# A change to a kernel

A Trainium2 kernel in raw Bass for eight cores. Each change is traced through the code before it is run; then its result is given, and at the end why.

## The inputs

From the reference program:

~~~python
D_MODEL = 1024
BATCH = 1
SEQ = 1024
DEPTH = 1
DN_HEADS = 8
DN_HEAD_DIM = 128
DN_WIDTH = DN_HEADS * DN_HEAD_DIM
CONV_K = 4
CHUNK = 64
S5_WIDTH = D_MODEL // 2
S5_GROUP = 16
S5_GROUPS = S5_WIDTH // S5_GROUP
S5_STATE = 64
EPS = 1e-6
IN_COLS = 4 * DN_WIDTH + 2 * DN_HEADS + 2 * S5_WIDTH + 2 * D_MODEL
kernel_name = 'hybrid_deltanet_s5_adaln_block'
_drawn_inputs = setup_inputs
def setup_inputs(seed: int = 0) -> dict:
    key = jax.random.key(seed)
    ks = jax.random.split(key, 24)
    nrm = jax.random.normal
    L_, D_ = DEPTH, D_MODEL
    dt_dn = jnp.exp(jax.random.uniform(ks[4], (L_, DN_HEADS), minval=np.log(1e-3), maxval=np.log(1e-1)))
    lam_re = -0.5 + 0.01 * nrm(ks[8], (L_, S5_GROUPS, S5_STATE))
    lam_im = jnp.broadcast_to(np.pi * jnp.arange(S5_STATE, dtype=jnp.float32), (L_, S5_GROUPS, S5_STATE))
    return {
        'x': nrm(ks[0], (BATCH, SEQ, D_)),
        'c': nrm(ks[1], (BATCH, D_)),
        'w_ada': nrm(ks[2], (L_, D_, 3 * D_)) * (0.5 * D_ ** -0.5),
        'b_ada': 0.01 * nrm(ks[3], (L_, 3 * D_)),
        'w_in': nrm(ks[5], (L_, D_, IN_COLS)) * D_ ** -0.5,
        'dn_conv_w': nrm(ks[6], (L_, CONV_K, 3 * DN_WIDTH)) * CONV_K ** -0.5,
        'dn_a_log': jnp.log(jax.random.uniform(ks[7], (L_, DN_HEADS), minval=1.0, maxval=16.0)),
        'dn_dt_bias': dt_dn + jnp.log(-jnp.expm1(-dt_dn)),
        'dn_norm_w': 1.0 + 0.02 * nrm(ks[9], (L_, DN_HEAD_DIM)),
        'w_proj_a': nrm(ks[10], (L_, DN_WIDTH, D_)) * DN_WIDTH ** -0.5,
        's5_lambda_re': lam_re,
        's5_lambda_im': lam_im,
        's5_log_dt': jax.random.uniform(ks[11], (L_, S5_GROUPS), minval=np.log(1e-3), maxval=np.log(1e-1)),
        's5_b_re': nrm(ks[12], (L_, S5_GROUPS, S5_STATE, S5_GROUP)) * (2 * S5_GROUP) ** -0.5,
        's5_b_im': nrm(ks[13], (L_, S5_GROUPS, S5_STATE, S5_GROUP)) * (2 * S5_GROUP) ** -0.5,
        's5_c_re': nrm(ks[14], (L_, S5_GROUPS, S5_GROUP, S5_STATE)) * S5_STATE ** -0.5,
        's5_c_im': nrm(ks[15], (L_, S5_GROUPS, S5_GROUP, S5_STATE)) * S5_STATE ** -0.5,
        's5_d': nrm(ks[16], (L_, S5_WIDTH)),
        's5_glu_w': nrm(ks[17], (L_, S5_WIDTH, S5_WIDTH)) * S5_WIDTH ** -0.5,
        's5_glu_b': 0.01 * nrm(ks[18], (L_, S5_WIDTH)),
        'w_proj_b': nrm(ks[19], (L_, S5_WIDTH, D_)) * S5_WIDTH ** -0.5,
        'w_out': nrm(ks[20], (L_, D_, D_)) * D_ ** -0.5,
        'final_norm_w': 1.0 + 0.02 * nrm(ks[21], (D_,)),
    }
def setup_inputs(seed=0):
    import zlib
    import numpy as np
    out = dict(_drawn_inputs(seed))
    spreads = {}
    factors = {'b_ada': 8.0,
     'dn_norm_w': 22.071,
     's5_lambda_re': 64.0,
     's5_lambda_im': 43.816,
     's5_log_dt': 54.088,
     's5_b_re': 54.088,
     's5_b_im': 62.424,
     's5_c_re': 54.032,
     's5_c_im': 60.472,
     's5_glu_b': 64.0,
     'final_norm_w': 7.864,
     's5_glu_w': 3.725}
    for name, (base, spread) in spreads.items():
        noise = np.random.default_rng([zlib.crc32(name.encode()), seed]).standard_normal(out[name].shape)
        drawn = base * np.exp(spread * noise) if base else spread * noise
        out[name] = __import__('jax').numpy.asarray(drawn.astype(out[name].dtype))
    for name, factor in factors.items():
        out[name] = (out[name] * factor).astype(out[name].dtype)
    return out
~~~

## The kernel

This version passes the check below. Parts that the changes do not touch are left out, as marked.

~~~python
from contextlib import ExitStack
import concourse.bass as bass
from concourse import mybir
CORES = 8
P = 128
D = 1024
T = 1024
OWN = T // CORES
HEADS, HD = 8, 128
KT = D // P
NT = T // P
HALF = T // 2
# ... lines 13 to 16 left out
CG = P // GI
STEP = 8
NCH = T // STEP
# ... lines 20 to 22 left out
CW = 512
SUB = 16
LEVELS = (None, 16, 32, 64)
NL = len(LEVELS)
NM = NL - 1
NQ, GT = 2, NT // 2
# ... lines 29 to 35 stand in the diff
OWN_TILES = CW * KT // D
OWN_BLOCKS = ["z0", "z1", "ga0", "ga1", "gb0", "gb1"]
# ... lines 38 to 41 left out
def tile_of_turn(t):
    return TILE_DN + 3 * min(t, HEADS) + OWN_TILES * len([n for n in OWN_TURN if n < t])
# ... lines 44 to 50 left out
RW, RS = 3, 3
RL = 7
TILES_S5B = range(TILE_GLU + 1, TILE_DN)
TILE_LAST = tile_of_turn(TURNS - 1)
TILES_LAST = range(TILE_LAST + RW, TILE_LAST + RW + 11)
TILES_TAIL = range(TILE_OUT, NTILES)
LO_ON_DVE = set(range(TILE_GLU + 3, TILE_DN + 2, 2)) | {TILE_GLU} | set(range(TILE_LAST + 4, TILE_OUT, 2)) | set(range(TILE_OUT + 3, NTILES, 2))
F32, F32R = mybir.dt.float32, mybir.dt.float32r
# ... lines 59 to 65 stand in the diff
            return lambda name, shape, dt=F32: c.enter_context(nc.sbuf_tensor(name, shape, dt))
        def sem(name):
            return ctx.enter_context(nc.semaphore(name))
        sb = sb_in(ctx)
        cst = sb("cst", [P, NCONST, P])
# ... lines 71 to 73 left out
        cols = sb("cols", [P, HEADS, NCOL, NT])
        hH = sb("hH", [P, KT, T], F32R)
        hL = sb("hL", [P, KT, T], F32R)
        ps = ctx.enter_context(nc.psum_tensor("ps", [P, 8, 512], F32))
        ident = cst[:, IDENT, :]
# ... lines 79 to 84 stand in the diff
                    return raw_more[tiles][t - tiles[0]]
            return raw[:, t % RW, :]
# ... lines 87 to 96 left out
        def split_hi(act, t):
            act.wait_ge(w_landed[t % RL], 16 * (t // RL + 1))
            if t >= RS:
                act.wait_ge(w_used, t - RS + 1)
            act.activation(wH[:, t % RS, :], raw_of(t), ACT.Copy).then_inc(w_hi, 1)
        def split_lo(eng, t):
            eng.wait_ge(w_hi, t + 1)
            ins = eng.tensor_tensor(wL[:, t % RS, :], raw_of(t), wH[:, t % RS, :].bitcast(F32), ALU.subtract)
# ... lines 105 to 234 left out
        with ExitStack() as c1:
# ... lines 236 to 256 left out
            def h_lo(eng, k):
                eng.wait_ge(hH_done, k + 1)
                ins = eng.tensor_tensor(hL[:, k, :], xT[:, k, :], hH[:, k, :].bitcast(F32), ALU.subtract)
# ... lines 260 to 272 left out
            dgw, tmp, w1, ksb = (ada_place[:, n * CG * P:(n + 1) * CG * P].rearrange("p (g c) -> p g c", g=CG) for n in range(4))
# ... lines 274 to 286 left out
            W = HEADS * NT
# ... lines 288 to 293 left out
            flat = lambda t: t.rearrange("p g c -> p (g c)")
# ... lines 295 to 298 left out
            tab4 = [flat(tmp[:, :, :])[:, n * 512:n * 512 + GROUPS * STEP].rearrange("p (g c) -> p g c", g=GROUPS) for n in range(2)]
# ... lines 300 to 302 left out
            names = ("s5tab", "s5_rev", "un_done", "ug_full", "ug_done", "w_ready", "wT_full", "w1_done", "X_full",
                     "own_done", "pre_done", "J_full", "state", "p_done", "K_full", "ksb_done", "ksb_d", "dg_zero", "y_full",
                     "yo_done", "ba_in", "baH_done", "baL_done", "ba_full", "ba_copied", "J_copied", "ba_t", "ba_nat", "col_act", "col_dve", "col_pe")
            (s5tab, s5_rev, un_done, ug_full, ug_done, w_ready, wT_full, w1_done, X_full, own_done, pre_done, J_full, state,
             p_done, K_full, ksb_done, ksb_d, dg_zero, y_full, yo_done, ba_in, baH_done, baL_done, ba_full, ba_copied, J_copied, ba_t, ba_nat,
             col_act, col_dve, col_pe) = (sem(n) for n in names)
# ... lines 309 to 314 stand in the diff
            v4 = lambda t: t[:, :, :].rearrange("p g (k i) -> p g k i", i=GI)
            wt2 = s5c[:, :, :, :].rearrange("p a g i -> p (a g i)").rearrange("p (g c) -> p g c", g=CG)
            Bb = lambda c, i: s5b[:, c, g8(i), :].unsqueeze(2).to_broadcast([P, CG, STEP, GI])
            Av = lambda t, i: t[:, :, g8(i)].rearrange("p k g -> p g k").unsqueeze(3).to_broadcast([P, CG, STEP, GI])
# ... lines 319 to 322 left out
            def output_powers(eng, i, step, pt):
                C = lambda c, n: s5c[:, c, g8(i), :].unsqueeze(2).to_broadcast([P, CG, n, GI])
# ... lines 325 to 330 left out
            with nc.Block() as block:
                @block.sync
                def _(sp):
# ... lines 334 to 371 left out
                    for i in range(CT):
                        sp.wait_ge(yo_done, 2 * i + 2)
                        sp.dma_start(y_dram.rearrange("(c j) x -> c j x", j=STEP)[:, :, i * P:(i + 1) * P],
# ... lines 375 to 380 stand in the diff
                    act.dma_start(bada[:, :], a["bada"]).then_inc(small_in, 16)
                    def evict_x(n):
# ... lines 383 to 385 left out
                        act.activation(xT[:, :, n * P:(n + 1) * P], ps[:, 2 * (n % 2):2 * (n % 2) + 2, :].rearrange("p a (k t) -> p (a k) t", k=4),
                                       ACT.Copy).then_inc(xT_done, 1)
# ... lines 388 to 445 left out
                    act.activation(cols[:, :, C_BETA, :], ba[:, :, 0:HEADS].rearrange("p n h -> p h n"), ACT.Tanh, scale=0.5).then_inc(col_act, 1)
                    act.wait_ge(col_dve, 1)
                    act.activation(az, az, ACT.Exp, scale=-1.0).then_inc(col_act, 1)
                    act.wait_ge(col_act, 3)
                    act.activation(az, az, ACT.Ln, bias=1.0).then_inc(col_act, 1)
                    for i in range(CT):
# ... lines 452 to 454 left out
                        for n in range(2):
                            act.activation(yo[i % NY][:, :, 4 * n:4 * n + 4, :].rearrange("c j g i -> c g j i"),
                                           ps[0:OC, 4 + 2 * (i % 2) + n, :].rearrange("c (g j i) -> c g j i", g=4, j=STEP), ACT.Copy).then_inc(yo_done, 1)
                        if i == 1:
                            split_hi(act, TILE_LATE)
# ... lines 460 to 465 stand in the diff
                    pool.wait_ge(rstd_done, 1)
# ... lines 467 to 514 left out
                def _(pe):
# ... lines 516 to 628 left out
                    pe.matmul(ps[:, 3, :], cst[:, JSWAP, :], flat(t2), start=True, stop=True).then_inc(J_full, 1)
                    pe.wait_ge(state, 10)
                    for i in range(CT):
# ... lines 632 to 634 left out
                        if i == COL_AFTER:
                            pe.wait_ge(col_dve, 3)
# ... lines 637 to 643 stand in the diff
                        dve.wait_ge(sq_done, n + 1)
                        dve.tensor_scalar(ss[:, n:n + 1], ss[:, n:n + 1], 1.0 / D, EPS, ALU.mult, ALU.add).then_inc(ms_done, 1)
                        dve.wait_ge(rstd_done, n + 2)
                        dve.tensor_scalar(xr[:, n % RX, :], xr[:, n % RX, :], rstd[:, n:n + 1], None, ALU.mult).then_inc(xn_done, 1)
                    def column_block(f):
                        m, half = ADA[f]
                        dve.wait_ge(ada_used, 2 * f + 2)
                        dve.tensor_tensor(pick[:, :, :], ps[:, 4 + f % 2, :].rearrange("p (q d) -> p q d", q=4),
                                          cst[:, IDENT:IDENT + 1, :].to_broadcast([P, 4, P]), ALU.mult).then_inc(ada_out, 1)
# ... lines 653 to 761 left out
                    for i in range(CT):
# ... lines 763 to 766 left out
                        X = ps[:, 2:4, :].rearrange("p a (g c) -> p (a g) c", g=4)
# ... lines 768 to 798 left out
                    dve.tensor_tensor(z, ba[:, :, HEADS:2 * HEADS].rearrange("p n h -> p h n"),
                                      dtb.unsqueeze(2).to_broadcast([P, HEADS, NT]), ALU.add).then_inc(ba_nat, 1)
                    dve.wait_ge(ba_nat, 2)
                    dve.scalar_tensor_tensor(fl(az), fl(z), -1.0, fl(z), ALU.mult, ALU.max).then_inc(col_dve, 1)
                    dve.wait_ge(col_act, 4)
                    dve.scalar_tensor_tensor(fl(az), fl(z), 0.0, fl(az), ALU.max, ALU.add).then_inc(col_dve, 1)
# ... lines 805 to 817 stand in the diff
        tstack = ExitStack()
        yb = sb_in(tstack)("yb", [P, D])
# ... lines 820 to 971 left out
        with ExitStack() as c5:
            s5 = sb_in(c5)
# ... lines 974 to 980 left out
            dec7 = [s5(f"dec7{n}", [P, P]) for n in range(2)]
            kn = [s5(f"kn{n}", [P, NT, P]) for n in range(2)]
            Y = [s5(f"Y{n}", [P, NT, P]) for n in range(2)]
            vb, N_, X, mb, rg = (s5(n, [P, NT, P]) for n in ("vb", "Nm", "X", "mb", "rg"))
            R = s5("R", [P, NT, P // 2])
            pick16 = s5("pick16", [P, SUB - 1, P])
            eye16 = s5("eye16", [P, SUB])
            cw = s5("cw", [P, HEADS, 3 * CONV_K])
            csc = s5("csc", [P, 2, 6, NT])
            mh = s5("mh", [P, NT])
            ssk = s5("ssk", [P, 2, NT])
            st = s5("state_", [P, P])
            rb = s5("rb", [P, P])
# ... lines 994 to 999 stand in the diff
            X16, T16, N16 = (R[:, :, n * SUB:(n + 1) * SUB] for n in range(3))
# ... lines 1001 to 1008 stand in the diff
            conv_th = {s: sem("conv_th_" + s) for s in "qkv"}
            conv_ready = {s: sem("conv_ready_" + s) for s in "qkv"}
            acc_free = [sem("acc_free0"), sem("acc_free1")]
            a_full, a_free = [sem("a_full0"), sem("a_full1")], [sem("a_free0"), sem("a_free1")]
            r_full, r_done = [sem("r_full0"), sem("r_full1")], [sem("r_done0"), sem("r_done1")]
# ... lines 1014 to 1024 stand in the diff
                fills += [OWN_BLOCKS[n] for n in blocks_of_turn(t)]
# ... lines 1026 to 1030 left out
            quad = lambda tile, g: tile[:, GT * g:GT * g + GT, :]
            odd = lambda tile, n0, n1, b: tile[:, n0:n1, :].rearrange("p n (q two b) -> p n q two b", two=2, b=b)[:, :, :, 1, :]
            bank4 = lambda b: ps[:, b, :].rearrange("p (n d) -> p n d", n=GT)
            lev_r = lambda g: ps[:, LB + g, 0:GT * P // 2].rearrange("p (n d) -> p n d", n=GT)
            lev_y = lambda g: ps[:, LB + g, GT * P // 2:GT * P].rearrange("p (n d) -> p n d", n=GT)
            KS, AP, ST, QS = (ps[:, CB, n * P:(n + 1) * P] for n in range(4))
            KQ, O2, QQ = ps[:, SB, 0:P], ps[:, SB, P:2 * P], ps[:, SB, 2 * P:2 * P + 1]
            col = lambda h, c, n: cols[:, h, c, n:n + 1]
            chunk = lambda tile, n: tile[:, n * P:(n + 1) * P]
            UNITS_HEAD = 40
# ... lines 1041 to 1046 stand in the diff
                return slot + 1 if t < HEADS else -(-units_of(t) * (slot + 1) // SLOTS)
            def own_tiles_after(t, slot):
# ... lines 1049 to 1091 left out
            def units(pe, t, u0, u1):
                own0 = UNITS_HEAD if t < HEADS else 0
                for u in range(u0, min(u1, units_of(t))):
                    if u >= own0 + KT * len(blocks_of_turn(t)):
                        projection_unit(pe, u - own0 - KT * len(blocks_of_turn(t)))
                    elif u >= own0:
# ... lines 1098 to 1100 left out
            with nc.Block() as block:
                @block.sync
                def _(sp):
                    sp.dma_start(cw[:, :, :], a["conv"]).then_inc(S["cw_in"], 16)
# ... lines 1105 to 1113 stand in the diff
                            for g in range(NQ):
                                sp.wait_ge(y_lev[g], (NL - 1) * HEADS)
                        elif t == TILES_LAST[6]:
                            for g in range(NQ):
                                sp.wait_ge(a_full[g], a_no(HEADS - 1, ST_NV) + 1)
                        elif t == TILES_LAST[8]:
                            sp.wait_ge(S["o_done"], HEADS - 1)
                        load_w(sp, t)
                @block.tensor
                def _(pe):
                    def fill_a(h, stage, g):
                        if a_no(h, stage):
                            pe.wait_ge(a_free[g], a_no(h, stage))
                        return ps[:, AB + g, :]
                    def transposes(h, stage, g, src):
                        bank = fill_a(h, stage, g)
                        for n in range(GT):
                            tr = pe.transpose(bank[:, n * P:(n + 1) * P], src(GT * g + n), ident)
                        tr.then_inc(a_full[g], 1)
                    def keys(h):
# ... lines 1134 to 1148 stand in the diff
                            for n in range(GT):
                                c = chunk(kc[h % 3], GT * g + n)
                                mm = pe.matmul(bank[:, n * P:(n + 1) * P], c, c, start=True, stop=True)
                            mm.then_inc(a_full[g], 1)
                    def substitution(h, i):
                        pe.wait_ge(S["sub_done"], SUB_STEPS * h + 1 + 2 * i)
                        if i == 0 and not h:
                            pe.wait_ge(S["cw_in"], 64)
                        if i == 0 and h >= 2:
                            pe.wait_ge(S["o_done"], h - 1)
                        pe.matmul(ps[:, SB, 0:NT * (i + 1)], pick16[:, i, :], X16[:, :, 0:i + 1], start=True, stop=True).then_inc(S["sub_full"], 1)
                    def first_level(h):
                        for g in range(NQ):
                            pe.wait_ge(x_done[g], h + 1)
                            transposes(h, ST_M1, g, lambda n: X[:, n, :])
                    def level_r(h, l):
                        b = LEVELS[l]
                        for g in range(NQ):
                            if l < NM:
# ... lines 1168 to 1174 stand in the diff
                                c = GT * g + n
                                if l < NM:
                                    mm = pe.matmul(lev_r(g)[:, n, :], mb[:, c, :], odd(Y[h % 2], c, c + 1, b)[:, 0, :, :], start=True, stop=True)
                                else:
                                    mm = pe.matmul(lev_r(g)[0:b, n, :], N_[b:P, c, 0:b], Y[h % 2][b:P, c, b:P], start=True, stop=True)
                            mm.then_inc(r_full[g], 1)
                    def level_y(h, l):
                        for g in range(NQ):
                            pe.wait_ge(r_done[g], (NL - 1) * h + l)
                            if l >= 2:
                                pe.wait_ge(a_free[g], a_no(h, ST_X1) + l - 1)
# ... lines 1186 to 1197 left out
                    def chain(h, c):
# ... lines 1199 to 1209 left out
                        elif part == 1:
# ... lines 1211 to 1213 left out
                            if n:
                                pe.wait_ge(S["rb_done"], (NT - 1) * h + n)
                            elif h:
                                pe.wait_ge(S["o1_done"], h)
                            pe.matmul(AP, Y[h % 2][:, n, :], vb[:, n, :] if n == 0 else rb[:, :], start=True, stop=True).then_inc(S["ap_full"], 1)
                        else:
                            pe.wait_ge(S["xs_done"], NT * h + n + 1)
                            if n < LAST:
                                pe.matmul(ST, kn[h % 2][:, n, :], xs[:, :], start=True, stop=True).then_inc(S["st_full"], 1)
                            else:
                                pe.matmul(QS, qc[:, :], st[:, :], start=True, stop=True).then_inc(S["kq_full"], 1)
                    def own_attention(h):
                        pe.wait_ge(S["at_done"], h + 1)
                        pe.matmul(O2, attnT[:, :], xs[:, :], start=True, stop=True).then_inc(S["o2_full"], 1)
# ... lines 1228 to 1235 stand in the diff
                            gram(t)
                            units(pe, t, 38, units_of(t))
                            continue
                        for s in range(SLOTS):
                            if b < HEADS:
                                if s < SUB - 1:
                                    substitution(b, s)
                                elif s == SUB:
                                    first_level(b)
                                elif s >= SLOT_LEVEL:
                                    (level_r, level_y)[(s - SLOT_LEVEL) % 2](b, (s - SLOT_LEVEL) // 2 + 1)
                            units(pe, t, units_after(t, s - 1), units_after(t, s))
                            if c >= 0:
# ... lines 1249 to 1256 stand in the diff
                                pe.wait_ge(S["on_done"], g + 3)
                                for k in range(GT * g, min(GT * g + GT, HEADS - 1)):
                                    tr = pe.transpose(ps[:, AB + g, k % GT * P:(k % GT + 1) * P], Oall[:, k, :], ident)
                                tr.then_inc(S["turned"], 1)
                        u = units_after(t, SLOTS - 1)
                        if t < HEADS:
# ... lines 1263 to 1269 stand in the diff
                            own_attention(c)
                        if b < HEADS:
# ... lines 1272 to 1274 left out
                def _(act):
                    def evict(h, s, half):
# ... lines 1277 to 1279 left out
                        else:
                            act.wait_ge(w_used, tile_of_turn(h) + "kqv".index(s) + 1)
# ... lines 1282 to 1289 left out
                        bank = acc_bank(name)
# ... lines 1291 to 1298 left out
                    def tanh(h, s):
                        act.wait_ge(conv_step[s], 3 * h + 3)
                        if s == "q":
                            act.activation(cin["q"][:, 0:OWN], acc_q[:, :], ACT.Tanh, scale=0.5).then_inc(conv_th[s], 1)
                        else:
                            acc = kc[h % 3] if s == "k" else vc
                            act.activation(cin[s][:, CONV_K - 1:], acc[:, :], ACT.Tanh, scale=0.5).then_inc(conv_th[s], 1)
                    def keys(h):
                        for g in range(NQ):
                            act.wait_ge(a_full[g], a_no(h, ST_NK) + 1)
                            if g == 0 and h >= 2:
                                act.wait_ge(S["st_full"], (NT - 1) * (h - 1))
                                act.wait_ge(S["c_dve"], 3 * (h - 1))
                            act.activation(quad(kn[h % 2], g), bank4(AB + g), ACT.Copy)
                            if h:
                                act.wait_ge(r_full[g], (NL - 1) * h)
                            for n in range(GT):
# ... lines 1316 to 1332 stand in the diff
                        half = int(name[-1])
                        if name[0] == "z":
                            act.activation(zraw[:, half * CW:(half + 1) * CW], acc_bank(name), ACT.Copy)
                            dst = ztan[:, half * CW:(half + 1) * CW]
                        else:
                            c0 = ("ga", "gb").index(name[:2]) * D + half * CW
                            if c0 >= D:
                                act.wait_ge(S["o_done"], HEADS - 1)
                            dst = gtan[:, c0:c0 + CW]
                        act.activation(dst, acc_bank(name), ACT.Tanh, scale=0.5).then_inc(acc_free[fill_no[name] % 2], 1)
# ... lines 1343 to 1347 left out
                    def scaled(h, n):
                        act.wait_ge(S["ap_full"], NT * h + n + 1)
                        if n < LAST:
                            act.activation(xs[:, :], AP, ACT.Copy, scale=col(h, C_ES, n)).then_inc(S["xs_done"], 1)
                        else:
                            act.activation(xs[:, :], AP, ACT.Copy).then_inc(S["xs_done"], 1)
                    def level_r(h, l):
                        for g in range(NQ):
                            act.wait_ge(r_full[g], (NL - 1) * h + l)
                            r = P if l < NM else LEVELS[l]
                            act.activation(quad(R, g)[0:r], lev_r(g)[0:r], ACT.Copy).then_inc(r_done[g], 1)
                    def level_x(h, l):
                        for g in range(NQ):
                            act.wait_ge(a_full[g], a_no(h, ST_X1) + l)
                            act.activation(quad(X, g), bank4(AB + g), ACT.Copy).then_inc(a_free[g], 1)
                    act.wait_ge(S["cw_in"], 64)
                    for t in range(TURNS):
# ... lines 1365 to 1373 stand in the diff
                            evict(t, "q", 0)
                            split_hi(act, tile + 4)
# ... lines 1376 to 1379 left out
                            for n in blocks_of_turn(t):
                                for u in range(OWN_TILES):
                                    split_hi(act, tile_of_own(n) + u + 2)
                                own(n)
                            continue
                        for s in range(SLOTS):
                            l, second = (s - SLOT_LEVEL) // 2 + 1, (s - SLOT_LEVEL) % 2
                            if b < HEADS and s >= SLOT_LEVEL and not second:
                                level_r(b, l)
                            if c >= 0 and (s + 1) % 3 == 1:
# ... lines 1390 to 1399 stand in the diff
                                elif s == SUB - 1:
                                    evict(t, "k", 1)
                                    split_hi(act, tile + 2)
                            else:
                                own_split(t, own_tiles_after(t, s - 1) if s else 0, own_tiles_after(t, s))
                            if c >= 1 and s == 0:
                                act.wait_ge(S["o_done"], c)
                                act.activation(sqj[:, :], Oall[:, c - 1, :], ACT.Square, accum_out=sso[:, c - 1:c]).then_inc(S["so_done"], 1)
                            if t == TURNS - 1 and s in (7, 8):
# ... lines 1409 to 1411 left out
                                act.activation(oT[0][:, GT * g:GT * g + n, :], bank4(AB + g)[:, 0:n, :], ACT.Copy).then_inc(S["turned_hi"], 1)
# ... lines 1413 to 1425 left out
                        if c >= 0:
                            act.wait_ge(S["kq_full"], 2 * c + 2)
                            act.activation(o1s[:, :], QS, ACT.Copy, scale=col(c, C_EG, LAST)).then_inc(S["o1_done"], 1)
                        if t < HEADS:
                            own_decay(t)
                            split_hi(act, tile + 3)
# ... lines 1432 to 1434 left out
                            split_hi(act, tile + 4)
                        else:
                            assert t < TURNS - 1 or own_tiles_after(t, SLOTS - 1) == TILE_OUT - tile - 2
                            if t == HEADS:
                                own(blocks_of_turn(t)[-1])
# ... lines 1440 to 1452 stand in the diff
                                pool.wait_ge(a_free[g], a_no(h, ST_KK) + 1)
                                if h:
                                    pool.wait_ge(r_full[g], (NL - 1) * h)
                            elif l == 1:
                                pool.wait_ge(S["n16_done"], NQ * h + g + 1)
                            else:
                                pool.wait_ge(r_full[g], (NL - 1) * h + l - 1)
                            tt(quad(mb, g), quad(N_, g), cst[:, LEVEL0 + l:LEVEL0 + l + 1, :].to_broadcast([P, GT, P]), ALU.mult).then_inc(S["mb_done"], 1)
                    def scalings(h):
                        if h >= 2:
                            pool.wait_ge(S["rb_done"], (NT - 1) * (h - 1))
                        c = lambda n: csc[:, h % 2, n, :]
                        pool.wait_ge(S["c_dve"], 3 * h + 1)
                        tt(c(RK), c(SSE), mh[:, :], ALU.pow).then_inc(S["c_pool"], 1)
                        pool.wait_ge(S["c_dve"], 3 * h + 3)
                        tt(c(C2), c(C3), cols[:, h, C_EG, :], ALU.mult).then_inc(S["c_pool"], 1)
                        pool.wait_ge(S["c_pool"], 3 * h + 2)
                        tt(c(C1), cols[:, h, C_HB, :], c(RK), ALU.mult).then_inc(S["c_pool"], 1)
                    def own_decay(h):
                        pool.wait_ge(S["dt_act"], h + 1)
                        tt(dec7[h % 2][:, :], dec7[h % 2][:, :], cst[:, LE, :], ALU.mult).then_inc(S["dt_done"], 1)
                    def query_squares(h):
                        pool.wait_ge(conv_ready["q"], h + 1)
                        if h:
                            pool.wait_ge(S["o2_full"], h)
                        tt(qsq[:, :], qc[:, :], qc[:, :], ALU.mult).then_inc(S["qsq_done"], 1)
                    pool.memset(mh[:, :], -0.5).then_inc(S["const"], 1)
                    pool.wait_ge(S["const"], 1)
                    for t in range(TURNS):
# ... lines 1482 to 1488 stand in the diff
                            split_lo(pool, tile + 4)
                            scalings(t)
                            level(t, 0)
                            for n in blocks_of_turn(t):
                                for u in range(OWN_TILES):
# ... lines 1494 to 1500 stand in the diff
                            level(t, 0)
                            scalings(t)
                            own_decay(t)
# ... lines 1504 to 1527 left out
                def _(dve):
# ... lines 1529 to 1551 left out
                    def scalings(h):
                        dve.wait_ge(a_free[1], a_no(h, ST_NK) + 1)
                        if h >= 2:
                            dve.wait_ge(S["c_pool"], 3 * (h - 1))
                        c = lambda n: csc[:, h % 2, n, :]
                        dve.tensor_scalar(c(SSE), ssk[:, h % 2, :], 4 * EPS, None, ALU.add).then_inc(S["c_dve"], 1)
                        dve.wait_ge(S["c_dve"], 3 * h + 1)
                        dve.reciprocal(c(RK2), c(SSE)).then_inc(S["c_dve"], 1)
                        dve.wait_ge(S["c_dve"], 3 * h + 2)
                        tt(c(C3), cols[:, h, C_NB, :], c(RK2), ALU.mult).then_inc(S["c_dve"], 1)
# ... lines 1562 to 1570 stand in the diff
                        dve.wait_ge(S["mb_done"], NQ * NM * h + g + 1)
                        dve.tensor_reduce(quad(N16, g), quad(mb, g).rearrange("p n (q i) -> p n i q", i=SUB), AX, ALU.add).then_inc(S["n16_done"], 1)
                    def blocks_inverse(h):
                        dve.wait_ge(S["n16_done"], NQ * (h + 1))
                        dve.tensor_copy(X16[:, :, :], eye16[:, :].unsqueeze(1).to_broadcast([P, NT, SUB])).then_inc(S["sub_done"], 1)
                    def substitution(h, i):
# ... lines 1577 to 1580 left out
                        tt(T16[:, :, 0:i + 1], row, N16[:, :, i:i + 1].to_broadcast([P, NT, i + 1]), ALU.mult).then_inc(S["sub_done"], 1)
# ... lines 1582 to 1590 left out
                    def level_y(h, l):
                        for g in range(NQ):
                            dve.wait_ge(y_lev[g], (NL - 1) * h + l)
                            dve.wait_ge(a_free[g], a_no(h, ST_M1) + 1)
                            if l > 1:
                                dve.wait_ge(y_done[g], (NL - 1) * h + l - 1)
                            r = P if l < NM else LEVELS[l]
                            yv = quad(Y[h % 2], g).rearrange("p n (q two b) -> p (n q) two b", two=2, b=LEVELS[l])[0:r, :, 1, :]
                            tt(yv, yv, lev_y(g).rearrange("p n (q b) -> p (n q) b", b=LEVELS[l])[0:r], ALU.add).then_inc(y_done[g], 1)
                    def chain(h, c):
                        n, part = c // 3, c % 3
                        if part == 0:
                            dve.wait_ge(S["ks_full"], (NT - 1) * h + n)
                            dve.wait_ge(a_free[n // GT], a_no(h, ST_NV) + 1)
# ... lines 1605 to 1611 stand in the diff
                            dve.wait_ge(S["st_full"], (NT - 1) * h + n + 1)
                            if n == 0:
                                if h:
                                    dve.wait_ge(S["kq_full"], 2 * h)
                                dve.tensor_copy(st[:, :], ST).then_inc(S["s_done"], 1)
                            else:
                                dve.wait_ge(S["s_done"], (NT - 1) * h + n)
                                dve.scalar_tensor_tensor(st[:, :], st[:, :], col(h, C_EGL, n), ST, ALU.mult, ALU.add).then_inc(S["s_done"], 1)
                    def done_heads(s):
# ... lines 1621 to 1630 left out
                        elif s in (4, 5):
                            dve.wait_ge(S["ro_done"], 1)
                            dve.wait_ge(S["on_done"], 2)
                            for k in range(GT * (s - 4), min(GT * (s - 3), heads)):
                                ins = dve.scalar_tensor_tensor(Oall[:, k, :], Oall[:, k, :], ro[:, k:k + 1], zraw[:, k * HD:(k + 1) * HD],
# ... lines 1636 to 1722 left out
        with ExitStack() as c7:
# ... lines 1724 to 1741 left out
            bank4 = lambda b: ps[:, b, :].rearrange("p (n d) -> p n d", n=KT // 2)
            LH = HEADS - 1
            half = lambda n: slice(n * CW, (n + 1) * CW)
            quad = lambda t, n: t[:, n * KT // 2:(n + 1) * KT // 2, :]
            with nc.Block() as block:
# ... lines 1747 to 1754 left out
                def _(pe):
# ... lines 1756 to 1763 left out
                    for n in range(2):
                        pe.wait_ge(Z["mg_done"], 2 * n + 2)
                        for k in range(KT // 2):
                            col = n * CW + k * P
# ... lines 1768 to 1841 left out
def _layout(i):
# ... lines 1843 to 1863 left out
    col = lambda v: v.reshape(-1, P).T
# ... lines 1865 to 1867 left out
    cst = [p_ == f_, p_ <= f_, p_ > f_, p_ >= 0 * f_, 1.0 * (p_ == f_ + PS) - 1.0 * (p_ + PS == f_)]
# ... lines 1869 to 1896 left out
    for core in range(CORES):
# ... lines 1898 to 1904 left out
def kernel(**inputs):
# ... lines 1906 to 1908 left out
    nc = _bacc.Bacc("TRN2", target_bir_lowering=False, num_devices=1)
    maps = _layout(inputs)
# ... lines 1911 to 1916 stand in the diff
~~~

## The check

Each version is built for the chip and then run in the instruction-level simulator with its race detector on. The run must end, and the outputs must be finite and agree with the reference within bounds. A version can fail by a data race, a semaphore race, a deadlock, NaN or inf, wrong values, a read of memory that it has not written, or a refusal by the build. The simulator fills memory that was never written with NaN and refuses most reads of bytes that still belong to an earlier tile.

## Change 1, to the kernel above

~~~diff
--- before.py
+++ after.py
@@ -29,7 +29,7 @@
 SHIFT, SCALE, GATE = range(3)
 IDENT, LE, GT_, ONES, JSWAP, BLOCKS, LEVEL0 = range(7)
 NCONST = LEVEL0 + NL
-C_G, C_BETA, C_EG, C_ES, C_EGL, C_NB, C_HB = range(7)
+C_NG, C_BETA, C_EG, C_ES, C_EGL, C_NB, C_HB = range(7)
 NCOL = 7
 TILE_U, TILE_ZB, TILE_GLU, TILE_PB = 0, 4, 8, 10
 TILE_DN = 14
@@ -59,7 +59,7 @@
 ACT = mybir.ActivationFunctionType
 ALU = mybir.AluOpType
 AX = mybir.AxisListType.X
-def build_program(nc, a, out, y_dram):
+def build_program(nc, a, out, y_dram, g_dram):
     ctx = ExitStack()
     with ctx:
         def sb_in(c):
@@ -79,6 +79,7 @@
         w_landed = [sem(f"w_landed{n}") for n in range(RL)]
         w_hi, w_lo, w_lo_dve, w_used = sem("w_hi"), sem("w_lo"), sem("w_lo_dve"), sem("w_used")
         raw_more = {}
+        g_stored = sem("g_stored")
         def raw_of(t):
             for tiles in (TILES_S5B, TILES_LAST, TILES_TAIL):
                 if t in tiles:
@@ -309,6 +310,7 @@
             TILE_LATE = TILE_ZB + RW - 1
             taps_at = [ksb, raw_of(TILE_LATE).rearrange("p (g c) -> p g c", g=CG)]
             NK = len(taps_at)
+            g_rows = ksb[0:W, 0, :]
             dg_in = [sem(f"dg_in{n}") for n in range(NK)]
             y_stored = [sem(f"y_stored{n}") for n in range(NY)]
             g8 = lambda i: slice(i * CG, (i + 1) * CG)
@@ -375,6 +377,7 @@
                                      yo[i % NY].rearrange("c j g i -> c j (g i)")).then_inc(y_stored[i % NY], 16)
                     for n in range(NY):
                         sp.wait_ge(y_stored[n], 16 * CT // NY)
+                    sp.wait_ge(g_stored, 16)
                 @block.scalar
                 def _(act):
                     act.dma_start(cT[:, :], a["cT"]).then_inc(small_in, 16)
@@ -460,6 +463,9 @@
                         if i == COL_AFTER:
                             act.wait_ge(col_pe, 1)
                             act.activation(ex3.rearrange("p a b -> p (a b)"), ps[:, 3, 0:3 * HEADS * NT], ACT.Exp).then_inc(col_act, 1)
+                            act.activation(g_rows, ps[0:W, 3, 3 * W:3 * W + P], ACT.Copy).then_inc(col_act, 1)
+                            act.wait_ge(col_act, 6)
+                            act.dma_start(g_dram, g_rows).then_inc(g_stored, 16)
                 @block.gpsimd
                 def _(pool):
                     pool.memset(mhalf[:, :], -0.5).then_inc(rstd_done, 1)
@@ -637,7 +643,8 @@
                             gg = g.rearrange("p h n -> p (h n)")
                             pe.matmul(ps[:, 3, 0:W], cst[:, LE, :], gg, start=True, stop=True)
                             pe.matmul(ps[:, 3, W:2 * W], cst[:, GT_, :], gg, start=True, stop=True)
-                            pe.matmul(ps[:, 3, 2 * W:3 * W], cst[:, ONES, :], gg, start=True, stop=True).then_inc(col_pe, 1)
+                            pe.matmul(ps[:, 3, 2 * W:3 * W], cst[:, ONES, :], gg, start=True, stop=True)
+                            pe.matmul(ps[0:W, 3, 3 * W:3 * W + P], gg, cst[:, LE, :], start=True, stop=True).then_inc(col_pe, 1)
                 @block.vector
                 def _(dve):
                     def normalise(n):
@@ -805,13 +812,13 @@
                     dve.wait_ge(col_dve, 2)
                     dve.scalar_tensor_tensor(g, az, -1.0,
                                              ea.unsqueeze(2).to_broadcast([P, HEADS, NT]), ALU.mult, ALU.mult).then_inc(col_dve, 1)
-                    dve.wait_ge(col_dve, 3)
-                    dve.tensor_copy(cols[:, :, C_G, :], g).then_inc(col_dve, 1)
                     dve.tensor_scalar(cols[:, :, C_BETA, :], cols[:, :, C_BETA, :], 1.0, 0.5, ALU.add, ALU.mult).then_inc(col_dve, 1)
-                    dve.wait_ge(col_dve, 5)
+                    dve.wait_ge(col_dve, 4)
                     dve.tensor_scalar(cols[:, :, C_HB, :], cols[:, :, C_BETA, :], 0.5, None, ALU.mult).then_inc(col_dve, 1)
                     dve.tensor_scalar(cols[:, :, C_NB, :], cols[:, :, C_BETA, :], -1.0, None, ALU.mult).then_inc(col_dve, 1)
-                    dve.wait_ge(col_act, 5)
+                    dve.wait_ge(col_act, 6)
+                    g_cols = ps[:, 3, 0:W].rearrange("p (h n) -> p h n", n=NT)
+                    dve.tensor_scalar(cols[:, :, C_NG, :], g_cols, -1.0, None, ALU.mult).then_inc(col_dve, 1)
                     for n, c in enumerate((C_EG, C_ES, C_EGL)):
                         dve.tensor_copy(cols[:, :, c, :], ex3[:, n, :].rearrange("p (h n) -> p h n", n=NT)).then_inc(col_dve, 1)
         gstack.close()
@@ -994,6 +1001,7 @@
             xs = s5("xs", [P, P])
             o1s = s5("o1s", [P, P])
             sqj = s5("sqj", [P, P])
+            og = s5("og", [P, P])
             flat = lambda t: t[:, :, :].rearrange("p n d -> p (n d)")
             raw_more[TILES_LAST] = [flat(rg), kc[2][:, :], cin["k"][:, 0:D], flat(N_), flat(X), flat(mb), vc[:, :], cin["v"][:, 0:D],
                                     flat(Y[0]), flat(kn[0]), kc[0][:, :]]
@@ -1001,8 +1009,8 @@
             attnT = qsq
             SSE, RK, RK2, C1, C3, C2 = range(6)
             SOFF = {"q": 0, "k": CONV_K, "v": 2 * CONV_K}
-            names = ("cw_in", "halo", "const", "rg_done", "mb_done", "c_dve", "c_pool", "ks_full", "rb_done", "ap_full", "xs_done", "st_full",
-                     "s_done", "kq_full", "at_done", "o1_done", "o2_full", "o_done", "dt_full", "dt_act", "dt_done",
+            names = ("cw_in", "halo", "const", "rg_in", "rg_done", "mb_done", "c_dve", "c_pool", "ks_full", "rb_done", "ap_full", "xs_done", "st_full",
+                     "s_done", "kq_full", "at_done", "o1_done", "o2_full", "o_done", "dt_act", "dt_done",
                      "qsq_done", "half_full", "n16_done", "sub_full", "sub_done", "so_done", "den_done", "ro_done", "on_done", "turned", "turned_hi", "turned_lo")
             S = {n: sem("dn_" + n) for n in names}
             conv_step = {s: sem("conv_step_" + s) for s in "qkv"}
@@ -1014,11 +1022,11 @@
             y_lev, y_done = [sem("y_lev0"), sem("y_lev1")], [sem("y_done0"), sem("y_done1")]
             x_done = [sem("x_done0"), sem("x_done1")]
             AB, LB, SB, CB = 2, 4, 6, 7
-            ST_D, ST_NK, ST_KK, ST_M1, ST_X1, ST_X2, ST_NV = range(7)
+            ST_NK, ST_KK, ST_M1, ST_X1, ST_X2, ST_NV = range(6)
             def a_no(h, stage):
                 if stage <= ST_KK:
-                    return stage + (7 * h - 1 if h else 0)
-                return 3 + 7 * h + stage - ST_M1 + (3 if stage == ST_NV and h + 1 < HEADS else 0)
+                    return stage + (6 * h - 1 if h else 0)
+                return 2 + 6 * h + stage - ST_M1 + (2 if stage == ST_NV and h + 1 < HEADS else 0)
             fills = []
             for t in range(TURNS):
                 fills += [f"k{t}_0", f"k{t}_1", f"q{t}", f"v{t}_0", f"v{t}_1"] if t < HEADS else []
@@ -1041,6 +1049,7 @@
             SUB_STEPS = 1 + 2 * (SUB - 1)
             units_of = lambda t: (UNITS_HEAD if t < HEADS else 0) + KT * len(blocks_of_turn(t)) + (2 * (HEADS - 1) if t == TURNS - 1 else 0)
             SLOT_LEVEL = SUB + 1
+            DECAY_SLOT = 4
             SLOTS = SLOT_LEVEL + 2 * (NL - 1)
             LAST = NT - 1
             def units_after(t, slot):
@@ -1105,9 +1114,19 @@
                     sp.dma_start(eye16[:, :], a["eye16"]).then_inc(S["cw_in"], 16)
                     sp.dma_start(pick16[:, :, :], a["pick16"]).then_inc(S["cw_in"], 16)
                     sp.dma_start(nw[:, :], a["normw"]).then_inc(S["cw_in"], 16)
+                    def load_decay(h):
+                        if h:
+                            for g in range(NQ):
+                                sp.wait_ge(a_free[g], a_no(h - 1, ST_KK) + 1)
+                        sp.dma_start(flat(rg), g_dram[h * NT:(h + 1) * NT, :].rearrange("n t -> (n t)").unsqueeze(0).to_broadcast([P, T])).then_inc(S["rg_in"], 16)
+                    load_decay(0)
                     for t in range(TILE_DN + RW, TILE_OUT):
+                        for h in range(1, HEADS):
+                            if t == tile_of_turn(h + 1) + 2:
+                                load_decay(h)
                         if t == TILES_LAST[0]:
-                            sp.wait_ge(S["dt_full"], HEADS)
+                            for g in range(NQ):
+                                sp.wait_ge(a_free[g], a_no(HEADS - 1, ST_KK) + 1)
                             sp.wait_ge(conv_ready["k"], HEADS)
                             sp.wait_ge(S["o_done"], HEADS - 2)
                         elif t == TILES_LAST[3]:
@@ -1134,15 +1153,6 @@
                         pe.wait_ge(conv_ready["k"], h + 1)
                         for g in range(NQ):
                             transposes(h, ST_NK, g, lambda n: chunk(kc[h % 3], n))
-                    def decay(h):
-                        pe.wait_ge(S["rg_done"], h + 1)
-                        for g in range(NQ):
-                            bank = fill_a(h, ST_D, g)
-                            pe.matmul(bank, cst[:, LE, :], quad(rg, g).rearrange("p n d -> p (n d)"), start=True, stop=True).then_inc(a_full[g], 1)
-                    def own_decay(h):
-                        if h:
-                            pe.wait_ge(y_done[1], (NL - 1) * h)
-                        pe.matmul(ps[:, LB + 1, 0:P], rg[:, NT - 1, :], cst[:, LE, :], start=True, stop=True).then_inc(S["dt_full"], 1)
                     def gram(h):
                         for g in range(NQ):
                             bank = fill_a(h, ST_KK, g)
@@ -1168,7 +1178,6 @@
                                 pe.wait_ge(S["mb_done"], NQ * NM * h + NQ * l + g + 1)
                             if l == 1:
                                 pe.wait_ge(a_free[g], a_no(h, ST_M1) + 1)
-                                pe.wait_ge(S["dt_act"], h + 1)
                             else:
                                 pe.wait_ge(y_done[g], (NL - 1) * h + l - 1)
                             for n in range(GT):
@@ -1228,8 +1237,6 @@
                     for t in range(TURNS):
                         b, c = t - 1, t - 2
                         if t == 0:
-                            decay(t)
-                            own_decay(t)
                             units(pe, t, 0, 32)
                             keys(t)
                             units(pe, t, 32, 38)
@@ -1249,8 +1256,6 @@
                                 chain(c, s + 1)
                             if b < HEADS and s >= SLOT_LEVEL and (s - SLOT_LEVEL) % 2 and s < SLOTS - 1:
                                 level_x(b, (s - SLOT_LEVEL) // 2 + 1)
-                            if t < HEADS and s == SLOTS - 3:
-                                decay(t)
                             if t == TURNS - 1 and s in (6, 7):
                                 g = s - 6
                                 pe.wait_ge(a_free[g], a_no(HEADS - 1, ST_NV) + 1)
@@ -1263,7 +1268,6 @@
                             keys(t)
                             units(pe, t, u, u + 5)
                             gram(t)
-                            own_decay(t)
                             units(pe, t, u + 5, u + 9)
                             u += 9
                         if c >= 0:
@@ -1316,17 +1320,20 @@
                                 c = GT * g + n
                                 sq = act.activation(mb[:, c, :], ps[:, AB + g, n * P:(n + 1) * P], ACT.Square, accum_out=ssk[:, h % 2, c:c + 1])
                             sq.then_inc(a_free[g], 1)
-                    def decay(h):
-                        for g in range(NQ):
-                            act.wait_ge(a_full[g], a_no(h, ST_D) + 1)
-                            if h:
-                                act.wait_ge(r_full[g], (NL - 1) * h)
-                            act.activation(quad(N_, g), bank4(AB + g), ACT.Exp).then_inc(a_free[g], 1)
+                    def decay_offset(h, n):
+                        if n == 0:
+                            act.wait_ge(S["rg_in"], 16 * (h + 1))
+                        elif n == LAST:
+                            act.wait_ge(S["dt_done"], 2 * h + 1)
+                        act.activation(rg[:, n, :], rg[:, n, :], ACT.Relu, bias=col(h, C_NG, n)).then_inc(S["rg_done"], 1)
+                    def decay(h, g):
+                        act.wait_ge(S["rg_done"], (NT + NQ) * h + NT + g)
+                        act.activation(quad(rg, g), quad(rg, g), ACT.Exp, scale=-1.0).then_inc(S["rg_done"], 1)
                     def own_decay(h):
-                        act.wait_ge(S["dt_full"], h + 1)
+                        act.wait_ge(S["dt_done"], 2 * h + 1)
                         if h >= 2:
                             act.wait_ge(S["at_done"], h - 1)
-                        act.activation(dec7[h % 2][:, :], ps[:, LB + 1, 0:P], ACT.Exp).then_inc(S["dt_act"], 1)
+                        act.activation(dec7[h % 2][:, :], og[:, :], ACT.Exp).then_inc(S["dt_act"], 1)
                     def own(block_no):
                         name = OWN_BLOCKS[block_no]
                         act.wait_ge(w_used, tile_of_own(block_no) + OWN_TILES)
@@ -1365,9 +1372,12 @@
                         b, c = t - 1, t - 2
                         tile = tile_of_turn(t)
                         if t == 0:
-                            decay(t)
+                            split_hi(act, tile + 2)
+                            for n in range(NT):
+                                decay_offset(t, n)
+                            for g in range(NQ):
+                                decay(t, g)
                             own_decay(t)
-                            split_hi(act, tile + 2)
                             evict(t, "k", 0)
                             evict(t, "k", 1)
                             split_hi(act, tile + 3)
@@ -1390,10 +1400,12 @@
                                 scaled(c, (s + 1) // 3)
                             if b < HEADS and s >= SLOT_LEVEL and second and l < NL - 1:
                                 level_x(b, l)
+                            if t < HEADS and DECAY_SLOT <= s < DECAY_SLOT + NT:
+                                decay_offset(t, s - DECAY_SLOT)
+                            elif t < HEADS and s in (DECAY_SLOT + NT, DECAY_SLOT + NT + 1):
+                                decay(t, s - DECAY_SLOT - NT)
                             if t < HEADS and s == SLOTS - 3:
                                 tanh(t, "k")
-                            if t < HEADS and s == SLOTS - 1:
-                                decay(t)
                             if t < HEADS:
                                 if s == 9:
                                     evict(t, "k", 0)
@@ -1440,13 +1452,11 @@
                 @block.gpsimd
                 def _(pool):
                     tt = pool.tensor_tensor
-                    def log_decay(h):
+                    def own_offset(h):
+                        pool.wait_ge(S["rg_in"], 16 * (h + 1))
                         if h:
-                            for g in range(NQ):
-                                pool.wait_ge(a_full[g], a_no(h - 1, ST_D) + 1)
-                            pool.wait_ge(S["dt_full"], h)
-                        tt(rg[:, :, :], cst[:, GT_:GT_ + 1, :].to_broadcast([P, NT, P]),
-                           cols[:, h, C_G, :].unsqueeze(2).to_broadcast([P, NT, P]), ALU.mult).then_inc(S["rg_done"], 1)
+                            pool.wait_ge(S["dt_act"], h)
+                        pool.tensor_scalar(og[:, :], rg[:, LAST, :], col(h, C_NG, LAST), 0.0, ALU.add, ALU.min).then_inc(S["dt_done"], 1)
                     def level(h, l):
                         for g in range(NQ):
                             if l == 0:
@@ -1482,7 +1492,7 @@
                         b = t - 1
                         tile = tile_of_turn(t)
                         if t == 0:
-                            log_decay(t)
+                            own_offset(t)
                             split_lo(pool, tile + 2)
                             own_decay(t)
                             split_lo(pool, tile + 3)
@@ -1494,7 +1504,7 @@
                                     split_lo(pool, tile_of_own(n) + u + 2)
                         elif t < HEADS:
                             level(b, 1)
-                            log_decay(t)
+                            own_offset(t)
                             split_lo(pool, tile + 2)
                             for l in range(2, NM):
                                 level(b, l)
@@ -1562,9 +1572,12 @@
                     def system(h, g):
                         dve.wait_ge(S["c_dve"], 3 * h + 3)
                         dve.wait_ge(a_full[g], a_no(h, ST_KK) + 1)
+                        dve.wait_ge(S["rg_done"], (NT + NQ) * h + NT + g + 1)
+                        if h:
+                            dve.wait_ge(r_full[g], (NL - 1) * h)
                         for n in range(GT):
                             c = GT * g + n
-                            ins = dve.scalar_tensor_tensor(N_[:, c, :], N_[:, c, :], csc[:, h % 2, C3, c:c + 1], ps[:, AB + g, n * P:(n + 1) * P],
+                            ins = dve.scalar_tensor_tensor(N_[:, c, :], rg[:, c, :], csc[:, h % 2, C3, c:c + 1], ps[:, AB + g, n * P:(n + 1) * P],
                                                            ALU.mult, ALU.mult)
                         ins.then_inc(a_free[g], 1)
                     def blocks_system(h, g):
@@ -1605,7 +1618,7 @@
                             dve.scalar_tensor_tensor(rb[:, :], KS, csc[:, h % 2, C2, n:n + 1], vb[:, n, :], ALU.mult, ALU.add).then_inc(S["rb_done"], 1)
                             if n == LAST:
                                 dve.wait_ge(S["kq_full"], 2 * h + 1)
-                                dve.wait_ge(S["dt_done"], h + 1)
+                                dve.wait_ge(S["dt_done"], 2 * h + 2)
                                 dve.tensor_copy(ssq[:, h:h + 1], QQ)
                                 tt(attnT[:, :], KQ, dec7[h % 2][:, :], ALU.mult).then_inc(S["at_done"], 1)
                         elif part == 2 and n < LAST:
@@ -1911,6 +1924,7 @@
     aps = {n: nc.dram_tensor(f"in_{n}_dram", v.shape, mybir.dt.from_np(v.dtype), kind="ExternalInput").ap() for n, v in maps[0].items()}
     out = nc.dram_tensor("out_0_dram", (OWN, D), F32, kind="ExternalOutput").ap()
     y_dram = nc.dram_tensor("y_scratch", (OWN, S5W), F32, kind="Internal").ap()
-    build_program(nc, aps, out, y_dram)
+    g_dram = nc.dram_tensor("g_scratch", (HEADS * NT, P), F32, kind="Internal").ap()
+    build_program(nc, aps, out, y_dram, g_dram)
     r = _run(nc, [{f"in_{n}_dram": v for n, v in m.items()} for m in maps], core_ids=list(range(CORES)))
     return np.concatenate([r.results[c]["out_0_dram"] for c in range(CORES)])[None]
~~~

### Trace

1. The hunks, in order.
- C_G becomes C_NG at index 0.
- build_program takes g_dram. New semaphore g_stored.
- g_rows = ksb[0:W, 0, :]. sync waits g_stored 16 at the end of that block.
- ACT copies ps[0:W, 3, 3W:3W+P] into g_rows, then stores it by DMA.
- PE adds a fourth matmul into bank 3, and col_pe moves onto it.
- DVE drops the C_G copy, renumbers col_dve, waits col_act 6 and writes C_NG from bank 3.
- og is new. dt_full goes, rg_in comes. ST_D goes, and a_no shrinks to 6 stages.
- sync gains load_decay, and the wait at TILES_LAST[0] changes.
- PE loses decay and own_decay, and level_r loses its dt_act wait.
- ACT gets decay_offset, an in-place decay and own_decay from og. Pool gets own_offset.
- DVE system reads rg and writes N_. The at_done step waits dt_done 2h+2. g_scratch is declared.

2. Algebra of the square decay. The old matmul had LE stationary against rg = GT·g, so out[t,s] is the sum of g over s < p <= t, that is G_t - G_s, and 0 above the diagonal. The new rg[p,n,f] holds G_f, the bias is -G_p, Relu gives max(G_s - G_t, 0), and Exp with scale -1 gives exp(G_t - G_s) for s <= t and 1 elsewhere. Same matrix, same orientation.

3. Algebra of the own chunk. The old out[s,t] was G_t - G_s for t > s, else 0. The new `og = min(rg[LAST] + NG, 0)` has partition s and free t, so it gives the same values; g sums are negative, so the min zeroes only t < s. The LE mask follows in Pool's own_decay. Precision: a difference of cumulative sums replaces a direct sum. With a sum near two thousand, fp32 loses roughly 1e-4 in the exponent, a modest error.

4. The new matmul. gg is [P, 64] stationary, LE is [P, 128] moving, output 64 partitions by columns 192 to 319 of bank 3, inside 512. Row w = h*NT+n, so `g_dram[h * NT:(h + 1) * NT, :]` is head h's eight rows, flattened to 1024 and broadcast to rg. start=True clears bits only, and no group is open there.

5. Do the column counts still add up? col_act reaches 4 at Ln, 5 at the Exp of ex3 and 6 at the Copy. The DMA waits 6, and DVE waits 6 before reading bank 3, so DVE and ACT do not meet in that bank. col_dve: 1, 2, g = 3, beta = 4, and the next wait is 4. PE waits 3, which is still g. Printed y work uses banks 4 upward, so bank 3 stays quiet.

6. Is ksb free when g_rows is written? The printed chain is: PE waits col_dve 3, which DVE gives after its own loop over CT, then col_pe, then the ACT copy. COL_AFTER and the users of taps_at are left out. A tap still to be read from ksb by a later i would be a race; the printed lines neither show nor exclude it. The store itself is closed by `sp.wait_ge(g_stored, 16)` before the block ends, so the reads of g_dram in the later block follow it.

7. a_no by hand. h=0: NK 0, KK 1, M1 2, X1 3, X2 4. h=1: NK 5, KK 6. NV(0) = 2+3+2 = 7, M1(1) = 8, X1 9, X2 10, NK(2) 11, KK(2) 12, NV(1) 13. Last head: M1 44, X1 45, X2 46, NV(7) = 2+42+3 = 47, and NV(6) = 43. No gap or repeat. For h=0 NK the wait is skipped, which is right for a first fill.

8. rg_done counts. Each head adds 8 offsets and 2 exps. h=0: offsets 1..8, exp g=0 waits 8, exp g=1 waits 9, system waits 9 and 10. h=3: exps wait 38 and 39, system 39 and 40. h=7: system 79 and 80. All increments come from ACT's queue.

9. dt_done counts. own_offset(h) makes 2h+1, Pool's own_decay(h) makes 2h+2. ACT overwrites rg[LAST] only after `dt_done, 2 * h + 1`, so Pool has read the raw row. og is rewritten after dt_act h. DVE waits 2h+2 before using dec7. These fit.

10. Can load_decay(h) overwrite live rg? It waits a_free of KK(h-1)+1 on both g, given by system(h-1), the last reader; Pool's read and ACT's in-place work precede system through rg_done. rg_in therefore never has two loads in flight. At TILES_LAST[0] the same wait with head 7 protects flat(rg).

11. Does the place in sync's queue deadlock? For h >= 1 the load stands ahead of tile_of_turn(h+1)+2. For heads without own blocks that is tile(h)+5. The preceding load_w is for tile(h)+4, whose raw slot was tile(h)+1, split at the end of turn h-1 as `tile + 4`. ACT needs rg_in at slot 4 of turn h. Had the load stood after tile(h)+5, it would need tile(h)+2, split at slot 15: a cycle. It stands before, so no cycle. For h=1, turn 0 splits `tile_of_own(n) + u + 2` up to tile(1)+1, which suffices. In turns 1 to 7 the printed ACT code handles no own block, so the arithmetic holds. tile(8)+2 is below TILES_LAST[0].

12. Pool's own_offset(t) precedes split_lo(tile+2), but the load it waits for needs only the previous turn's splits and system(t-1). In turn 0 ACT's split_hi(16) needs w_used 14, all from earlier stages. No cycle.

13. Removed waits. N_: the old r_full wait is now in system, `r_full[g], (NL - 1) * h`. That count is the final level of head h-1, issued on PE after levels 1 and 2 had waited for Pool's mb_done, so N_'s readers are finished. The final level_r precedes the turn's end, so DVE does not stall for ever.

14. Bank LB+1: PE's own_decay carried y_done[1] at 3h, and level_r carried dt_act. With the first gone, does level_r(h,1) meet DVE still reading lev_y(1) of head h-1? Bank LB+0 never had that wait. DVE's strict FIFO puts level_y(h-1,3) before the inverse steps of head h, whose sub_done PE waits for in `substitution` before slot 17. Both banks are closed by that chain.

15. Operands. Pool reads SBUF only. system has one PSUM tensor. Relu takes a per-partition bias. The DMA destination is SBUF with 128 partitions, source F32 DRAM with a repeated read, which is allowed. og adds 512 bytes per partition; the SBUF total cannot be formed.

16. Weighing: no fault follows from the printed lines. The riskiest new access with a closing line is the reload of rg, closed by `sp.wait_ge(a_free[g], a_no(h - 1, ST_KK) + 1)` and by its place in the tile loop. What stays open is the reuse of ksb near COL_AFTER and the space for og. The forecast is a pass.

Verdict before the run: it passes the check (chance of passing: 77 in 100).

### Result

The version passed the check. It also gave the right result on a Trainium2 chip.

## Why change 1 passed

A near version failed with a data race:

~~~text
PsumBankConflict: PSUM bank conflict (core 0): Activation READ(ps) and the earlier DVE READ(ps) both use PSUM bank 3, partitions 0-31, and nothing orders them: the earlier instruction is DVE instruction #285 and engine Activation is only synchronized with DVE instructions through #281.
Prior Instruction I-1627 : DVE TensorScalarPtr wait:S[col_pe]>=1 out=[dt.float32@cols_set:[[448, 128], [56, 8], [1, 8]]] in=[dt.float32@ps_set+1536:[[4096, 128], [1, 64]], -1] op0=AluOpType.mult reverse0=False op1=AluOpType.bypass reverse1=False apply_transpose=False is_tensor_scalar_addr=False is_scalar_tensor_tensor=False is_tensor_tensor_scan=False negate_second_output=False  update:S[col_dve]++1
[cut]
~~~

From that version to this one:

~~~diff
--- before.py
+++ after.py
@@ -817,8 +817,7 @@
                     dve.tensor_scalar(cols[:, :, C_HB, :], cols[:, :, C_BETA, :], 0.5, None, ALU.mult).then_inc(col_dve, 1)
                     dve.tensor_scalar(cols[:, :, C_NB, :], cols[:, :, C_BETA, :], -1.0, None, ALU.mult).then_inc(col_dve, 1)
-                    dve.wait_ge(col_pe, 1)
+                    dve.wait_ge(col_act, 6)
                     g_cols = ps[:, 3, 0:W].rearrange("p (h n) -> p h n", n=NT)
                     dve.tensor_scalar(cols[:, :, C_NG, :], g_cols, -1.0, None, ALU.mult).then_inc(col_dve, 1)
-                    dve.wait_ge(col_act, 5)
                     for n, c in enumerate((C_EG, C_ES, C_EGL)):
                         dve.tensor_copy(cols[:, :, c, :], ex3[:, n, :].rearrange("p (h n) -> p h n", n=NT)).then_inc(col_dve, 1)
~~~

The likeliest break was PSUM bank 3, which gained new readers. After `col_pe` rises, ACT reads it twice: the `Exp` into `ex3` over columns 0 to 191 (`col_act` 5) and the `Copy` into `g_rows` over partitions 0 to 63, columns 192 to 319 (`col_act` 6). DVE also reads columns 0 to 63 as `g_cols`.

Here DVE first executes `dve.wait_ge(col_act, 6)`. Both ACT increments sit on the reading instructions, so both reads have completed, and the matmuls before them through `col_pe`.

In the near version that line was `dve.wait_ge(col_pe, 1)`. It ordered DVE behind PE only. DVE instruction #285 could read the bank beside ACT, while ACT was synchronised with DVE only through #281. The message does not print the ACT instruction; it is likely the `Exp` or the `Copy`.

The deciding rule comes from the Trainium skill's PSUM page and agrees with the message: two engines may not touch one bank and quadrant at once, reads and disjoint columns included. The page adds that colliding reads mostly return wrong data with an error status, so the near version risks harm on a chip (not run).

The trace in hindsight. Step 5 decided it: it put both ACT reads before `col_act` 6 and DVE's read after it. The recount holds: `a_no` gives 47 for the last `ST_NV`, `rg_done` ends at 80, and `col_dve` is 3 at g and 4 at beta. Step 6 rested on left-out users of `ksb`; step 11 relied on the left-out body of `load_w` and on `OWN_TURN`; step 14 on the left-out DVE turn loop. The pass of the check settles, for the checker, the `ksb` reuse and the load order in the simulator, and the space for `og` in the build. The correct chip result supports the values there, but does not prove every ordering.

To carry over. When a change adds a PSUM reader on one engine, list every other engine's access to that bank, reads and disjoint columns included. Check that the new read waits for the last of those before it to complete, and not only for the matmul that filled the bank, and that those after it wait for the new read.
